# A change to a kernel

A Trainium2 kernel in Tile. Each change is traced through the code before it is run; then its result is given, and at the end why.

## The inputs

From the reference program:

~~~python
D_MODEL = 1024
BATCH = 1
SEQ = 512
DEPTH = 2
BLOCK = 128
EPS = 1e-6
HEAD_DIM = 64
SB_HEADS = 8
SW_HEADS = 8
SW_KV_HEADS = 2
SW_GROUP = SW_HEADS // SW_KV_HEADS
WINDOW = 128
SB_WIDTH = SB_HEADS * HEAD_DIM
SW_Q_WIDTH = SW_HEADS * HEAD_DIM
SW_KV_WIDTH = SW_KV_HEADS * HEAD_DIM
EVEN_SPLITS = [SB_WIDTH, SB_WIDTH, SB_WIDTH, SW_Q_WIDTH, SW_KV_WIDTH, SW_KV_WIDTH]
EVEN_IN_WIDTH = sum(EVEN_SPLITS)
EVEN_OUT_WIDTH = SB_WIDTH + SW_Q_WIDTH
REL_BUCKETS = 32
REL_MAX_DIST = 128
MLA_HEADS = 16
MLA_NOPE_DIM = 64
MLA_ROPE_DIM = 32
MLA_V_DIM = 64
MLA_Q_RANK = 384
MLA_KV_RANK = 256
MLA_DOWN_WIDTH = MLA_Q_RANK + MLA_KV_RANK + MLA_ROPE_DIM
ROPE_THETA = 10000.0
FFN_HIDDEN = -(-8 * D_MODEL // (3 * 256)) * 256
N_EVEN = (DEPTH + 1) // 2
N_ODD = DEPTH // 2
F32 = jnp.float32
DEPTH_2 = 1
MIX_DIM = D_MODEL
RWKV_HEADS = 8
RWKV_HEAD_DIM = 64
RWKV_DIM = RWKV_HEADS * RWKV_HEAD_DIM
LORA_W = 64
LORA_A = 64
LORA_G = 128
DIFF_HEADS = 4
DIFF_HEAD_DIM = 64
Q_BLOCK = 128
def setup_inputs(seed=0):
    out = dict(first_inputs(seed))
    for name, value in second_inputs(seed + 1).items():
        if name != "x":
            out[name + "_2"] = value
    return out
def setup_inputs(seed=0):
    import zlib
    import numpy as np
    out = dict(_drawn_inputs(seed))
    spreads = {}
    factors = {'even_sinks': 2.958,
     'mla_q_norm': 8.0,
     'mla_kv_norm': 7.014,
     'k_k_2': 8.0,
     'ln_x_b_2': 5.959,
     'lambda_q1_2': 4.301,
     'lambda_k1_2': 4.157,
     'lambda_q2_2': 5.789,
     'conv_b_2': 3.486}
    for name, (base, spread) in spreads.items():
        noise = np.random.default_rng([zlib.crc32(name.encode()), seed]).standard_normal(out[name].shape)
        drawn = base * np.exp(spread * noise) if base else spread * noise
        out[name] = __import__('jax').numpy.asarray(drawn.astype(out[name].dtype))
    for name, factor in factors.items():
        out[name] = (out[name] * factor).astype(out[name].dtype)
    return out
~~~

## The kernel

This version passes the check below. Parts that the changes do not touch are left out, as marked.

~~~python
import math
from contextlib import ExitStack
import numpy as np
import concourse.bass as bass
import concourse.tile as tile
from concourse import mybir
F32 = mybir.dt.float32
F32R = mybir.dt.float32r
I32 = mybir.dt.int32
AF = mybir.ActivationFunctionType
ALU = mybir.AluOpType
AX = mybir.AxisListType
# ... lines 13 to 26 left out
    def tile(self, shape, dtype, tag=None, name=None, bufs=None):
        self.n += 1
        return self.pools[(self.n - 1) % len(self.pools)].tile(shape, dtype, tag="p", name=name)
HALVES = slice(0, 256), slice(256, 512)
class Edge:
    def __init__(self, net):
        self.net, self.qs = net, [[], []]
        self.sums = net.pb[3].tile([128, S], F32, tag="p", name="sums")
# ... lines 35 to 45 left out
    def norm(self, i):
        net, nc, tt = self.net, self.net.nc, slice(2 * i, 2 * i + 2)
        n = len(self.qs[i])
        for j, q in enumerate(self.qs[i]):
            for t in (2 * i, 2 * i + 1):
                nc.tensor.matmul(self.sums[:, t:t + 1], q[:, t * 128:t * 128 + 128], net.ones[:, 0:1],
                                 start=j == 0 and t == 2 * i, stop=j == n - 1, skip_group_check=True)
        v = net.sm.tile([128, 2], F32, tag="v4", name="v4", bufs=4)
        nc.vector.tensor_scalar(out=v, in0=self.sums[:, tt], scalar1=1.0 / D, scalar2=1e-6, op0=ALU.mult, op1=ALU.add)
# ... lines 55 to 57 left out
    def spread(self, i):
        nc = self.net.nc
        ps = self.sums[:, 256:512]
        nc.tensor.matmul(ps, self.net.ones, self.dg[:, 2 * i:2 * i + 2, :].rearrange("p a b -> p (a b)"), start=True, stop=True)
        nc.scalar.copy(out=self.r[:, HALVES[i]], in_=ps)
class Net:
    def __init__(self, tc, A, stack, dbg=None):
# ... lines 65 to 67 left out
        self.wp = stack.enter_context(tc.tile_pool(name="wp", bufs=3))
        self.xp = stack.enter_context(tc.tile_pool(name="xp", bufs=1))
        self.sm = stack.enter_context(tc.tile_pool(name="sm", bufs=2))
        self.wk = stack.enter_context(tc.tile_pool(name="wk", bufs=2))
# ... lines 72 to 79 left out
        self.pb = [self.pool(stack, f"p{i}", n, PSUM) for i, n in enumerate((2, 3, 2, 1))]
    def banks(self, *ids):
        return Banks([self.pb[i] for i in ids])
    def load(self):
        nc, A = self.nc, self.A
        self.early = {}
        for k in range(NT):
            nc.sync.dma_start(out=self.x[k], in_=A["xT"][k])
            if k in (0, 2, 4):
                self.early[k // 2] = raw = self.wp.tile([128, 1024], F32, tag="raw", name="raw", bufs=3)
                nc.sync.dma_start(out=raw, in_=A["w_va"][k // 2])
        nc.sync.dma_start(out=self.ident, in_=A["ident"])
    def trig(self):
        nc = self.nc
        pos = self.xp.tile([128, S], I32, tag="xh0", name="posi")
# ... lines 95 to 117 left out
    def pool(self, stack, name, bufs=1, space=None):
        kw = {"reuse_waits": "tile"} if space is None else {"space": space}
        return stack.enter_context(self.tc.tile_pool(name=name, bufs=bufs, **kw))
    def chunk(self, ap, eng=None, raw=None, parts=None):
        nc, n = self.nc, ap.shape[-1]
        if raw is None:
            raw = self.wp.tile([128, 1024], F32, tag="raw", name="raw", bufs=3)
            nc.sync.dma_start(out=raw[:, :n], in_=ap)
        hi, lo = parts or [self.wp.tile([128, 1024], F32R, tag=n_, name=n_, bufs=2) for n_ in ("whi", "wlo")]
        nc.scalar.copy(out=hi[:, :n], in_=raw[:, :n])
# ... lines 128 to 157 left out
    def split(self, hi, lo, src, eng=None):
        self.nc.scalar.copy(out=hi, in_=src)
        (eng or self.nc.vector).tensor_sub(out=lo, in0=src, in1=f(hi))
    def prep(self, k, src, g, xh, xl, c=slice(0, S), tag="acc"):
        nc = self.nc
        src_, src, xh, xl = src, src[:, c], xh[:, c], xl[:, c]
        nc.scalar.activation(out=xh, in_=src, func=AF.Copy, scale=g)
        nc.vector.scalar_tensor_tensor(out=xl, in0=src, scalar=g, in1=f(xh), op0=ALU.mult, op1=ALU.subtract)
        self.squares(k, src_, c, tag)
    def rsqrt(self, v, shape, tag, tables=False):
# ... lines 168 to 171 left out
        if tables:
            nc.scalar.activation(out=t, in_=v, func=AF.Ln)
            nc.scalar.activation(out=y, in_=t, func=AF.Exp, scale=-0.5)
# ... lines 175 to 186 left out
    def bcast(self, psp, col, name, tag="r"):
# ... lines 188 to 195 left out
        nc.scalar.copy(out=r, in_=ps)
# ... lines 197 to 212 left out
    def even_attn(self):
        nc, A = self.nc, self.A
        with ExitStack() as st:
            pp = self.pool(st, "ea", 1)
            w2 = self.pool(st, "eaw", 2)
            pg, pz, pa, pv = [self.banks(i) for i in range(4)]
            self.load()
# ... lines 220 to 228 left out
            col, rbc = self.rms(pa, D, 1e-6, "rbc", "a")
# ... lines 230 to 233 left out
            for t in range(4):
                nc.scalar.activation(out=va[:, t, :], in_=pss[t], func=AF.Copy, scale=col[:, t:t + 1])
            R = slice(0, 64), slice(64, 128)
            def queries(wap, scale, tag):
# ... lines 238 to 240 left out
                nc.vector.scalar_tensor_tensor(out=qt, in0=psq, scalar=scale, in1=rbc, op0=ALU.mult, op1=ALU.mult)
                qq = [w2.tile([128, S], F32R, tag=f"{tag}q{e}", name="qq", bufs=EB[3] if tag == "b" else 2) for e in range(2)]
                ql = w2.tile([128, S], F32R, tag=tag + "l", name="ql", bufs=EB[tag == "b"])
                for e in range(2):
                    nc.scalar.copy(out=qq[e][R[e]], in_=qt[R[e]])
# ... lines 246 to 248 left out
            def keys(wap, pool, tag):
# ... lines 250 to 254 left out
                for e in range(2):
                    nc.scalar.copy(out=kk[e][R[e]], in_=kt[R[e]])
# ... lines 257 to 262 left out
            def sb_pair(p, qkt, es=""):
# ... lines 264 to 269 left out
                if es != "0":
                    outs[p] = pp.tile([128, S], F32, name=f"o{p}")
                    nc.scalar.copy(out=outs[p], in_=po)
            def sw_pair(p, q, es=""):
# ... lines 274 to 276 left out
                for e in [int(c) for c in es or "01"]:
                    self.sw_head(p + 4 * e, q[e], kb[e], vb, o, bias, (pa, "a"), (pz, "s") if p > 1 else (pa, "a"), w2)
# ... lines 279 to 290 left out
            nc.scalar.copy(out=vb, in_=pst)
            bias = self.sw_bias(pp, w2, pa)
# ... lines 293 to 308 left out
        return self.project_out([(pg, "g"), (pz, "s"), (pa, "a"), (pg, "g"), (pz, "s"), (pa, "a"), (pz, "s")], "w_outa", oh, ol, CUT[0])
    def sb_head(self, qk, tri, v, po, pz, w2):
# ... lines 311 to 315 left out
        for kb in (3, 2, 1, 0):
# ... lines 317 to 330 left out
            if kb == 3:
                parts, ws = (sp,), (tri_f, one_f)
            else:
# ... lines 334 to 337 left out
                parts, ws = (sh, sl), (tri_r, one_r)
            for part in parts:
# ... lines 340 to 343 left out
            later.append((kb, n, parts, ws[1]))
# ... lines 345 to 350 left out
    def sw_bias(self, pp, w2, pa):
# ... lines 352 to 359 left out
        ps = pa.tile([128, S], F32, tag="a", name="psbias")
# ... lines 361 to 369 left out
    def sw_head(self, h, q, k, vb, o, bias, pa, pb, w2):
        nc = self.nc
        za = pa[0].tile([128, S], F32, tag=pa[1], name="za")
        zb = pa[0].tile([128, S], F32, tag=pa[1], name="zb")
# ... lines 374 to 380 left out
        for n, z, a, b in blocks:
            nc.vector.tensor_tensor_reduce(out=s[:, a:a + b], in0=z, in1=bias[:, h, 256 - b:256], op0=ALU.add,
                                           op1=ALU.min, scale=1.0, scalar=BIG, accum_out=st[:, n:n + 1])
        nc.vector.tensor_scalar(out=st[:, 0:4], in0=st[:, 0:4], scalar1=self.nsink[:, h:h + 1], scalar2=None, op0=ALU.min)
        for n, z, a, b in blocks:
            nc.scalar.activation(out=s[:, a:a + b], in_=s[:, a:a + b], func=AF.Exp, scale=-1.0, bias=st[:, n:n + 1],
# ... lines 387 to 394 left out
        for lo, hi in ((0, 4), (4, 7)):
            pt = pb[0].tile([128, S], F32, tag=pb[1], name="pt")
            for i in range(lo, hi):
                nc.tensor.transpose(pt[:, (i - lo) * 128:(i - lo) * 128 + 128], s[:, where[i][2]:where[i][2] + 128], self.ident)
            eng = nc.vector.tensor_copy if lo else nc.scalar.copy
# ... lines 400 to 402 left out
        po = pb[0].tile([128, S], F32, tag=pb[1], name="pw")
# ... lines 404 to 407 left out
        nc.scalar.copy(out=o[r], in_=po[r])
    def project_out(self, banks, w, oh, ol, cut):
        v_, g_ = self.nc.vector, self.nc.gpsimd
# ... lines 411 to 415 left out
        with self.tc.tile_pool(name="po", bufs=1, side="right") as pw, self.tc.manual_schedule(engines={mybir.EngineType.PE}):
# ... lines 417 to 421 left out
            for i, c in enumerate(HALVES):
                for m in range(8):
                    p_, n_ = banks[(8 * i + m) % len(banks)]
                    ps = p_.tile([128, S], F32, tag=n_, name="pso")[:, 0:256]
                    if not i:
                        ws.append([pw.tile([128, n], F32R, name=f"w{j}{m}") for j in "hl"])
                        self.chunk(self.A[w][m][:, cut * 128:], g_ if m in PJL else None, None, ws[m])
# ... lines 429 to 442 left out
    def mla_attn(self):
        nc, A = self.nc, self.A
        with ExitStack() as st:
# ... lines 446 to 480 left out
            for half in range(2):
                hi, lo = self.chunk(A["w_mv"][half])
                for t in range(4):
# ... lines 484 to 488 left out
                    nc.scalar.activation(out=va[:, t, half * 512:half * 512 + 512], in_=ps, func=AF.Copy, scale=ckv[:, t:t + 1])
            psr = pg.tile([128, S], F32, tag="g", name="psr")
            nc.tensor.matmul(psr, sel, c, start=True, stop=True)
            for i in range(2):
                nc.scalar.copy(out=ke[0][i][64:128], in_=psr[64:128])
                nc.scalar.copy(out=ke[1][i][0:64], in_=psr[0:64])
# ... lines 495 to 525 left out
                    self.split(qp[0], qp[1], qt[:, 128:], nc.gpsimd if MQL[e] else None)
                    q.append((qt, *qp))
                po = pv.tile([128, S], F32, tag="o", name="po")
                for e in range(2):
                    c = slice((2 * p + e) * 64, (2 * p + e) * 64 + 64)
                    for b in range(4):
                        s, sm = self.scores(q[e], kt[e], b, mask, take, take)
                        n = 128 * b + 128
                        (nc.vector if b == 3 else nc.gpsimd).tensor_scalar(out=s[:, :n], in0=s[:, :n], scalar1=sm[:, 2:3], scalar2=None, op0=ALU.mult)
                        self.values(po[64 * e:64 * e + 64], lambda kb: va[:, kb, c], s, b, take, take)
                self.split(oh[p], ol[p], po)
        return self.project_out([(pg, "g"), (pt, "t"), (pg, "g"), (pz, "s"), (pt, "t"), (pz, "s")], "w_mo", oh, ol, CUT[1])
    def turns(self, where):
        n = dict.fromkeys(where, 0)
        def take(name, shape=[128, S], dtype=F32):
            p_, tag, bufs = where[name][n[name] % len(where[name])]
            n[name] += 1
            return p_.tile(shape, dtype, tag=tag, name=name, bufs=bufs)
        return take
    def scores(self, q, kt, b, table, ps, w2, total=None):
        nc = self.nc
        n = 128 * b + 128
        z = ps("z")
        s = w2("s")
        st = self.sm.tile([128, 4], F32, tag="smst", name="smst", bufs=4)
        if b and isinstance(q, tuple):
            c = slice(b * 128 - 128, b * 128)
            self.mm3(z[:, :n], q[1][:, c], q[2][:, c], kt[1][:, 0:n], kt[2][:, 0:n], True, True)
        else:
            if isinstance(q, tuple):
                q, kt = q[0], kt[0]
            nc.tensor.matmul(z[:, :n], q[:, b * 128:b * 128 + 128], kt[:, 0:n], start=True, stop=True)
        nc.vector.tensor_tensor_reduce(out=s[:, :n], in0=z[:, :n], in1=table[:, 512 - n:512], op0=ALU.add, op1=ALU.min,
                                       scale=1.0, scalar=3.0e38, accum_out=st[:, 0:1])
        nc.scalar.activation(out=s[:, :n], in_=s[:, :n], func=AF.Exp, scale=-1.0, bias=st[:, 0:1],
                             accum_out=st[:, 1:2] if total is None else total)
        if total is None:
            nc.vector.reciprocal(out=st[:, 2:3], in_=st[:, 1:2])
        return s, st
    def values(self, po, v, s, b, pt, w2):
        self.weighted(po, v, self.turned(s, b, pt, w2), b)
    def turned(self, s, b, pt, w2):
        nc = self.nc
        n = 128 * b + 128
        t = pt("t")
        for kb in range(b + 1):
            c = slice(kb * 128, kb * 128 + 128)
            nc.tensor.transpose(t[:, c], s[:, c], self.ident)
        w = w2("w")
        (nc.scalar.copy if b % 2 else nc.vector.tensor_copy)(out=w[:, :n], in_=t[:, :n])
        return w
    def weighted(self, po, v, w, b):
        nc = self.nc
        for kb in range(b + 1):
            nc.tensor.matmul(po[:, b * 128:b * 128 + 128], v(kb), w[:, kb * 128:kb * 128 + 128], start=kb == 0, stop=kb == b)
    def parts4(self, t, piece, eng=None):
        T = [], []
        for i in range(2):
            hi, lo = piece(), piece()
            self.split(hi, lo, t[:, 2 * i:2 * i + 2, :], eng)
            T[0].append(hi)
            T[1].append(lo)
        return T
    def product(self, ps, w, t, start):
        for j in range(2):
            c = ps[:, 256 * j:256 * j + 256]
            for k in range(4):
                o = 512 * j + 128 * k
                (wh, wl), (th, tl) = [p[:, o:o + 128] for p in w], [p[k // 2][:, k % 2, :] for p in t]
                first = start and j == 0 and k == 0
                for n, (l, r) in enumerate(((wh, th), (wh, tl), (wl, th))):
                    self.nc.tensor.matmul(c, l, r, start=first and n == 0, stop=k == 3 and n == 2, skip_group_check=True)
    def sevenths(self, w, npairs, T, pool, w2, banks, place, done, at, after):
        nc = self.nc
        v_, g_, s_ = nc.vector, nc.gpsimd, nc.scalar
        two = lambda t: t.rearrange("p (a b) -> p a b", a=2)
        raws = self.turns({"r": [(self.wp, "raw", 3)] * 3 + [(pool, "raw", RAWS)] * RAWS,
                           "h": [(self.wp, "whi", 2)] * 2 + [(pool, "whi", 1)] * W3,
                           "l": [(self.wp, "wlo", 2)] * 2 + [(pool, "wlo", 1)] * W3})
        def load(p, b):
# ... lines 606 to 611 stand in the diff
            return hi, lo
        ahead = []
        def first(a11):
            p1 = banks.tile([128, S], F32, name="p1")
            self.product(p1, parts(a11), T[0], True)
            s1 = w2.tile([128, S], F32, tag="s1", name="s1", bufs=AHEAD + 1)
            s_.copy(out=s1, in_=p1)
            return p1, s1
        for p in range(AHEAD):
            ahead.append(first(load(p, 0)))
            at(p)
        for p in range(AHEAD):
            self.product(ahead[p][0], parts(load(p, 1), g_ if p in APL else None), T[1], False)
            at(AHEAD + p)
# ... lines 626 to 663 stand in the diff
    def ffn(self, i, edge):
        nc, A = self.nc, self.A
        v_, g_ = nc.vector, nc.gpsimd
        with ExitStack() as st:
            pp = self.pool(st, "ff", 1)
            w2 = self.pool(st, "ffw", 2)
            pw = st.enter_context(self.tc.tile_pool(name="ffr", bufs=1, side="right"))
            pg = self.banks(*FFB[i])
            place = lambda n: pp.tile([128, 4, 256], F32R if n != "y" else F32, tag="a", name=n, bufs=2 * ROUND + 2)
            own = iter([(pp, f"t{j}") for j in range(12)] + [(self.xp, f"x{n}{k}") for k in range(8) for n in "hl"])
            def piece():
                p_, tag = next(own)
                return p_.tile([128, 2, 256], F32R, tag=tag, name="t")
            y = [place("y") for _ in range(4)]
            def scaled(q):
                c = HALVES[q // 2]
                for k in range(4):
                    kk = k + 4 * (q % 2)
                    g = self.col(f"ffn_norm{i}", kk)
                    if q in YP:
                        nc.scalar.activation(out=y[q][:, k, :], in_=self.x[kk][:, c], func=AF.Copy, scale=g)
                        g_.tensor_tensor(out=y[q][:, k, :], in0=y[q][:, k, :], in1=edge.r[:, c], op=ALU.mult)
                    else:
                        v_.scalar_tensor_tensor(out=y[q][:, k, :], in0=self.x[kk][:, c], scalar=g, in1=edge.r[:, c], op0=ALU.mult, op1=ALU.mult)
            T = []
            with self.tc.high_priority(HP):
                for q in range(2):
                    scaled(q)
                    T.append(self.parts4(y[q], piece, g_ if q in TPL else None))
# ... lines 693 to 704 stand in the diff
                T.append(self.parts4(t4, piece, g_ if 6 in TPL else None))
            def at(n):
                if n == ATN[0]:
                    edge.norm(1)
                if n == ATN[1]:
                    edge.spread(1)
            parts = {}
            hs, cs = {}, {}
            def places(p):
                cs[p] = c = w2.tile([128, 3, 2, 256], F32, tag="c", name="c", bufs=1)
                return [c[:, q] for q in range(3)]
            def done(p, q, ps):
                if q == 0:
                    hs[p] = w2.tile([128, 4, 256], F32, tag="h", name="h", bufs=1)
                    gate, up, r, eng = ps[:, 0:256], ps[:, 256:512], 0, v_
                elif p == NF // 2 - 1:
                    gate, up, r, eng = cs[p][:, q - 1, 0, :], cs[p][:, q - 1, 1, :], q, v_
                elif q == 2:
                    gate, up, r, eng = cs[p][:, :, 0, :], cs[p][:, :, 1, :], slice(1, 4), g_
                else:
                    return
                h = hs[p][:, r, :]
                nc.scalar.activation(out=h, in_=gate, func=AF.Silu)
                eng.tensor_tensor(out=h, in0=h, in1=up, op=ALU.mult)
                if p not in parts:
                    parts[p] = place("ah"), place("al")
                if p == NF // 2 - 1:
                    self.split(parts[p][0][:, r, :], parts[p][1][:, r, :], h)
                elif q == 2:
                    self.split(*parts[p], hs[p])
            def down(a, b, ahead=0):
                flat = lambda t, e: t[:, 2 * e:2 * e + 2, :].rearrange("p a b -> p (a b)")
                w = A[f"w_dn{i}"]
                jobs = []
                for m in range(8):
                    ps = pg.tile([128, S], F32, tag="g", name="pd")
                    jobs.append((m, ps, self.chunk(w[m][:, 256 * a:256 * b])))
                    def part(ps, wm, p):
                        for e in range(2):
                            c = slice(256 * (p - a) + 128 * e, 256 * (p - a) + 128 * e + 128)
                            self.mm3(ps, wm[0][:, c], wm[1][:, c], flat(parts[p][0], e), flat(parts[p][1], e),
                                     p == a and e == 0, p == b - 1 and e == 1)
                    for p in range(a, b - 1):
                        part(ps, jobs[-1][2], p)
                    if m < ahead - 1:
                        continue
                    for m_, ps, wm in jobs:
                        part(ps, wm, b - 1)
                        v_.tensor_tensor(out=self.x[m_], in0=self.x[m_], in1=ps, op=ALU.add)
                    jobs = []
            n = 0
            with self.tc.manual_schedule(engines={mybir.EngineType.PE}):
                steps = self.sevenths(A[f"w_gu{i}"], NF // 2, T, pw, w2, pg, places, done, at, edge.last.ins)
                next(steps)
            rest()
            for p, _ in enumerate(steps):
                if p and p % ROUND == 0:
                    down(p - ROUND, p)
                    n = p
            if i == 0:
                self.trig()
            if not i or FAST[1]:
                self.tables()
            down(n, NF // 2, 2)
    def squares(self, k, src, c=slice(0, S), tag="acc"):
        nc = self.nc
        if k == 0:
            if c.start == 0:
                self.acc = self.sm.tile([128, S], F32, tag=tag, name="acc", bufs=1)
            nc.scalar.activation(out=self.acc[:, c], in_=src[:, c], func=AF.Square)
        else:
            t = self.wk.tile([128, S], F32, tag="sqt", name="sqt")[:, c]
            nc.scalar.activation(out=t, in_=src[:, c], func=AF.Square)
            return nc.gpsimd.tensor_add(out=self.acc[:, c], in0=self.acc[:, c], in1=t)
    def bridge(self, psp):
        nc = self.nc
        gg = self.sm.tile([128, 8], F32, name="gg", bufs=1)
        nc.vector.tensor_tensor(out=gg, in0=self.col("final_norm", 0, 8), in1=self.col("ln_pre", 0, 8), op=ALU.mult)
        xh = [self.xp.tile([128, S], F32R, tag=f"xh{k}", name=f"xh{k}") for k in range(NT)]
        xl = [self.xp.tile([128, S], F32R, tag=f"xl{k}", name=f"xl{k}") for k in range(NT)]
        acc2 = self.sm.tile([128, S], F32, tag="rq", name="acc2", bufs=1)
        for k in range(NT):
            self.prep(k, self.x[k], gg[:, k:k + 1], xh[k], xl[k])
            gf = self.col("final_norm", k)
            if k == 0:
                nc.scalar.activation(out=acc2, in_=self.x[k], func=AF.Square, scale=gf)
            else:
                t = self.wk.tile([128, S], F32, tag="sqt", name="sqt")
                nc.scalar.activation(out=t, in_=self.x[k], func=AF.Square, scale=gf)
                nc.gpsimd.tensor_add(out=acc2, in0=acc2, in1=t)
        got = {}
        def norms():
# ... lines 797 to 800 left out
            rf = got["rf"] = self.rsqrt(vf, [128, 4], "rf", FAST[1])
# ... lines 802 to 807 left out
        def keep(ks):
            if ks[0] == 0:
                got["b"] = self.bcast(psp, got["rf"], "rkv")
                self.hsp = self.A["scratch"].tile([NT, 128, S], F32, tag="hsp", name="hsp", bufs=1)
            for k in ks:
                nc.scalar.activation(out=self.x[k], in_=self.x[k], func=AF.Copy, scale=self.col("final_norm", k))
                nc.gpsimd.tensor_tensor(out=self.x[k], in0=self.x[k], in1=got["b"], op=ALU.mult)
# ... lines 815 to 828 left out
    def sigmoid(self, out, ps, bias, pool=None):
        nc = self.nc
        nc.scalar.activation(out=out, in_=ps, func=AF.Tanh, scale=0.5, bias=bias)
        (pool or nc.gpsimd).tensor_scalar(out=out, in0=out, scalar1=0.5, scalar2=0.5, op0=ALU.mult, op1=ALU.add)
    def block2_attn(self):
        nc, A = self.nc, self.A
        v_, g_, s_, t_ = nc.vector, nc.gpsimd, nc.scalar, nc.tensor
        with ExitStack() as st:
# ... lines 837 to 860 left out
            pb = [pp.tile([128, S + 1], F32, tag=f"pb{i}", name=f"pb{i}") for i in range(2)]
            e2 = [pp.tile([128, 8, 65], F32, tag=f"e2{i}", name=f"e2{i}") for i in range(2)]
            for i in range(2):
                g_.memset(pb[i][:, 0:1], 0.0)
                g_.memset(e2[i][:, :, 0:1], 1.0)
# ... lines 866 to 881 left out
            def shift(m, out, ps):
                b = pb[m % 2]
                v_.tensor_tensor(out=b[:, 1:], in0=ps, in1=rbc, op=ALU.mult)
                s_.activation(out=out, in_=b[:, 1:], func=AF.Copy, scale=omm[:, m:m + 1])
# ... lines 886 to 889 left out
            def decays(t):
# ... lines 891 to 902 left out
                s_.activation(out=E2[:, :, 1:65], in_=sw.rearrange("p (c t) -> p c t", t=64), func=AF.Exp, scale=-DECAY)
                s_.activation(out=sw, in_=sw, func=AF.Exp, scale=DECAY)
                v_.tensor_copy(out=dcs[:, t, :], in_=E2[:, :, 64])
            def project(t, name, m, mid=None, bufs=2):
                T[t][name] = w2.tile([128, S], F32, tag=name, name=name, bufs=bufs)
                shifted(m + t, T[t][name], g_ if name in WP else None, mid)
            def norm1(t):
                d = T[t]
                kk = d["kk"] = w2.tile([128, S], F32, tag="kk", name="kk")
                s_.activation(out=kk, in_=d["k"], func=AF.Square, scale=self.col("k_k", t))
# ... lines 913 to 919 left out
                s_.copy(out=rnb, in_=rn.rearrange("p (b e) -> p b e", e=2).unsqueeze(3).to_broadcast([128, 4, 2, 64]))
            def norm2(t):
# ... lines 922 to 931 left out
                g_.tensor_scalar(out=aa, in0=aa, scalar1=self.col("k_a", t), scalar2=oka[:, t:t + 1], op0=ALU.mult, op1=ALU.add)
# ... lines 933 to 940 left out
                g_.tensor_tensor(out=r, in0=r, in1=k, op=ALU.mult)
# ... lines 942 to 945 left out
                for x in range(2):
                    g_.tensor_tensor(out=bh[:, :, 1 - x, :], in0=B4[:, :, x, :], in1=dc[:, :, x, :], op=ALU.mult)
                g_.tensor_tensor(out=kh, in0=K, in1=dc, op=ALU.mult)
# ... lines 949 to 951 left out
            def turn(t, name):
# ... lines 953 to 959 left out
                if name == "v":
                    s_.copy(out=vt[:, :, c], in_=pt)
                    return
                for x in range(2):
                    h0 = slice(64 * (x ^ (name == "bh")), 64 * (x ^ (name == "bh")) + 64)
                    s_.copy(out=bkt[h0, x::2, c], in_=pt[h0])
# ... lines 966 to 975 left out
            def within(t, ii):
                for i in ii:
# ... lines 978 to 986 left out
                    for b in range(2):
                        u = slice(64 - 64 * par + 32 * b, 96 - 64 * par + 32 * b)
                        src = l_[u, :, 64 - 64 * par + 32 * b:96 - 64 * par + 32 * b]
                        if b:
                            g_.tensor_scalar(out=G[u, 2 * t + e::8, :], in0=src, scalar1=1.0, scalar2=None, op0=ALU.mult)
                        else:
                            s_.copy(out=G[u, 2 * t + e::8, :], in_=src)
# ... lines 994 to 1004 left out
            def diff_v(half):
                pss = [p_.tile([128, 2, 256], F32, tag=n_, name="psdv") for p_, n_ in ((pz, "s"), (ptp, "t"))]
                for c in range(2):
                    hi, lo = self.chunk(A["w_dv"][2 * half + c], g_)
# ... lines 1009 to 1017 left out
                for t in range(4):
                    s_.activation(out=dv[:, t, half * 256:half * 256 + 256], in_=pss[t // 2][:, t % 2, :], func=AF.Copy, scale=rc[:, t:t + 1])
# ... lines 1020 to 1033 left out
            with self.tc.manual_schedule(engines={mybir.EngineType.PE}):
# ... lines 1035 to 1043 left out
                s_.activation(out=wa[0:64], in_=wa[0:64], func=AF.Tanh)
# ... lines 1045 to 1064 left out
                for i in range(4, 8):
                    diff_qk(i, g_)
# ... lines 1067 to 1073 left out
            g_.tensor_scalar(out=zero.rearrange("p (a b) -> p a b", a=4), in0=self.ident.unsqueeze(1).to_broadcast([128, 4, 128]),
# ... lines 1075 to 1078 left out
            def rest():
# ... lines 1080 to 1083 left out
                for i in range(2):
                    S2.append(self.xp.tile([128, 4, 2, 64], F32, tag=f"xh{i}", name=f"S{i}"))
                    g_.memset(S2[i], 0.0)
# ... lines 1087 to 1098 left out
            def chunk_in(c):
# ... lines 1100 to 1106 left out
                s_.copy(out=uv2[V, c % 2, :], in_=vt[V, cp, :])
            def chunk_out(c):
# ... lines 1109 to 1112 left out
                s_.copy(out=y2[V, cp % 2, :], in_=banks[c][V])
                if par:
                    bv, y = yv(bv2, cp), yv(y2, cp)
                    g_.tensor_tensor(out=bv, in0=vt[:, cp, :].rearrange("p (h v) -> p h v", v=64),
                                     in1=bon[:, cp, :].unsqueeze(2).to_broadcast([128, 8, 64]), op=ALU.mult)
                    g_.tensor_tensor(out=y, in0=y, in1=bv, op=ALU.add)
                    self.group_norm(y)
            def norm_out(cp):
# ... lines 1121 to 1123 left out
                for t in range(4):
                    s_.activation(out=yr[t][:, cp * 128:cp * 128 + 128], in_=pt[:, t, :], func=AF.Identity,
                                  scale=self.col("ln_x_w", t), bias=self.col("ln_x_b", t))
# ... lines 1127 to 1133 left out
            with self.tc.manual_schedule(engines={mybir.EngineType.PE}):
# ... lines 1135 to 1137 left out
                for t in range(4):
                    for _, lo, hi in half:
                        g_.memset(TT[t][hi, :, :, 0:32], 0.0)
                        v_.tensor_copy(out=TT[t][lo, :, :, 0:32], in_=tT[lo, :, 2 * t:2 * t + 2, :])
                        s_.copy(out=TT[t][hi, :, :, 32:64], in_=tT[hi, :, 2 * t:2 * t + 2, :])
# ... lines 1143 to 1149 left out
                for hh in range(2):
                    ps = ((pg, pv)[hh]).tile([128, 4, 4, 32], F32, tag="go"[hh], name="psi")
                    corner(ps, hh, 2, lambda o, par, cp, h: t_.matmul(o, lm(par, cp, h)[half[par][1], half[par][0] + 32:half[par][0] + 64],
                                                                      tN[half[par][1], cp, h, :], start=True, stop=True),
                           lambda par, p: (s_.copy if par else v_.tensor_copy)(out=pm[half[par][2], :, 4 * hh:4 * hh + 4, :], in_=p))
                fill(VF[0], values1)
                for hh in range(2):
                    ps = pc.tile([128, 4, 4, 32], F32, tag="c", name="psi2")
                    corner(ps, hh, 1, lambda o, par, cp, h: t_.matmul(o, pm[half[par][2], cp, h, :], tT[half[par][2], cp, h, :], start=True, stop=True),
                           lambda par, p: [(s_.copy if par else v_.tensor_copy)(out=TT[2 * hh + i][half[par][1], :, :, 32:64], in_=p[:, :, 2 * i:2 * i + 2, :])
# ... lines 1160 to 1162 left out
                for c in range(8):
# ... lines 1164 to 1175 left out
                    for g in range(2):
# ... lines 1177 to 1179 left out
                        (s_.copy if g else v_.tensor_copy)(out=uv[U, 256 * g:256 * g + 256], in_=pu[U])
# ... lines 1181 to 1185 left out
                    if c < 7:
# ... lines 1187 to 1189 left out
                        for e in range(2):
# ... lines 1191 to 1193 left out
                            else:
                                old = S2[c % 2][E[e], :, e, :]
                                g_.tensor_tensor(out=new, in0=old, in1=dcs[E[e], :, c:c + 1].to_broadcast([64, 4, 64]), op=ALU.mult)
# ... lines 1197 to 1211 left out
            for t in range(4):
# ... lines 1213 to 1215 left out
                self.split(mh[t], ml[t], yr[t], g_ if t in SPL else v_)
# ... lines 1217 to 1234 left out
            def product(m, ps):
                for i, (k, (hi, lo)) in enumerate(sorted(enumerate(weights(m)), key=lambda k: KORD.index(k[0]))):
                    self.mm3(ps, hi, lo, mh[k], ml[k], i == 0, i == 7)
            first, ws = [], []
            def early():
                dvt = pp.tile([128, 2, 1024], F32R, tag="dv", name="wk")
                own = [None, None, [pp.tile([128, 1056], F32R, tag=f"bk{i}", name="wk")[:, 0:1024] for i in (2, 3)], (dvt[:, 0, :], dvt[:, 1, :])]
                ws.extend(self.chunk(A["w_gu2"][m], None, None, own[m]) for m in range(NFIRST))
            def after(i, mid):
# ... lines 1244 to 1252 left out
            self.post(self.take, product, mh, ml, "ln_post", lambda m: mo[m // 2][:, m % 2, :], 2, weights,
                      lambda k, c: self.prep(k, self.x[k], self.col("ln_ffn_pre", k), xh[k], xl[k], c, "rkv"), early, after)
        return xh, xl, first
    def post(self, take, product, yh, yl, gname, spare, nh, kept, then, early=lambda: None, after=lambda i, mid: mid()):
# ... lines 1257 to 1259 left out
        for m in range(8 - nh):
            ps = take("o")
            product(m, ps)
            q = self.wk.tile([128, S], F32, tag="sqt", name="sqt") if m else self.sm.tile([128, S], F32, tag="acc", name="acc", bufs=1)
            nc.scalar.activation(out=q, in_=ps, func=AF.Square)
            nc.scalar.activation(out=mo[m], in_=ps, func=AF.Copy, scale=self.col(gname, m))
# ... lines 1266 to 1271 left out
        sums = take("n")
# ... lines 1273 to 1275 left out
        def spread(i):
            ps = take("o")[:, 0:256]
            nc.tensor.matmul(ps, self.ones, dg[:, 2 * i:2 * i + 2, :].rearrange("p a b -> p (a b)"), start=True, stop=True)
            nc.scalar.copy(out=r[:, halves[i]], in_=ps)
        def half(i, at={}):
            c, qs, n = halves[i], [sq], 0
            for m, w in zip(range(8 - nh, 8), ws):
# ... lines 1283 to 1290 left out
                nc.scalar.activation(out=mo[m][:, c], in_=ps, func=AF.Copy, scale=self.col(gname, m))
                qs.append(q)
            return qs
        def norm(i, qs):
            tt = slice(2 * i, 2 * i + 2)
            for j, q in enumerate(qs):
                for t in (2 * i, 2 * i + 1):
                    nc.tensor.matmul(sums[:, t:t + 1], q[:, t * 128:t * 128 + 128], self.ones[:, 0:1],
                                     start=j == 0 and t == 2 * i, stop=j == nh, skip_group_check=True)
            v = self.sm.tile([128, 2], F32, tag="v4", name="v4", bufs=4)
            nc.vector.tensor_scalar(out=v, in0=sums[:, tt], scalar1=1.0 / D, scalar2=1e-6, op0=ALU.mult, op1=ALU.add)
# ... lines 1302 to 1309 left out
        with self.tc.manual_schedule(engines={mybir.EngineType.PE}):
# ... lines 1311 to 1314 left out
            after(0, lambda: spread(1))
            update(halves[1])
            after(1, lambda: None)
    def lam(self, w2, c8):
# ... lines 1319 to 1322 left out
        for i in range(2):
            t = self.wk.tile([128, S], F32, tag="sqt", name="lamt")
            nc.vector.tensor_tensor_reduce(out=t[:, 0:64], in0=lv[:, 128 * i:128 * i + 64], in1=lv[:, 128 * i + 64:128 * i + 128],
                                           op0=ALU.mult, op1=ALU.add, scale=1.0, scalar=0.0, accum_out=d[:, i:i + 1])
# ... lines 1327 to 1330 left out
    def inverse32(self, pp, G):
        v_ = self.nc.vector
        two = lambda t: (t[:, 0:1024].rearrange("p (a b) -> p a b", b=32),
                         t.rearrange("p (d q) -> p d q", d=2)[:, :, 0:512].rearrange("p d (a b) -> p d a b", b=32))
        L, Ld = two(pp.tile([128, 1056], F32, tag="bk0", name="Lb"))
        X, Xd = two(pp.tile([128, 1056], F32, tag="bk1", name="Xb"))
# ... lines 1337 to 1374 left out
    def diff_heads(self, dq, dk, dv, dist2, lam, take, pt, done):
        nc = self.nc
        n4 = [(h, b) for h in range(4) for b in BORD[h]]
        sc, ws, po, sums, late = {}, {}, {}, {}, []
        halves = slice(0, 64), slice(64, 128)
        def scale(h):
            nc.gpsimd.tensor_scalar(out=dist2[h % 2], in0=dist2[(h + 1) % 2], scalar1=0.25, scalar2=None, op0=ALU.mult)
        def squares(h):
            e = self.sm.tile([128, 4], F32, tag="deps", name="deps")
            nc.vector.scalar_tensor_tensor(out=e, in0=sums[h], scalar=1e-5 / (1.0 - LAM_INIT) ** 2, in1=sums[h], op0=ALU.mult, op1=ALU.mult)
# ... lines 1385 to 1391 left out
        for i in range(16 + LAG[1]):
            if i < 16:
                h, b = n4[i]
                n = 128 * b + 128
                if i % 4 == 0:
                    sums[h] = self.sm.tile([128, 4], F32, tag="dsum", name="dsum")
                sb = sums[h][:, b:b + 1]
                (s0, _), (s1, a1) = [self.scores(dq[h][r], dk[h][r], b, dist2[h % 2], take, take, sb if r.start == 0 else None) for r in halves]
                nc.vector.scalar_tensor_tensor(out=a1[:, 3:4], in0=a1[:, 2:3], scalar=lam, in1=sb, op0=ALU.mult, op1=ALU.mult)
                nc.vector.scalar_tensor_tensor(out=s0[:, :n], in0=s1[:, :n], scalar=a1[:, 3:4], in1=s0[:, :n], op0=ALU.mult, op1=ALU.subtract)
                sc[i] = s0
                if i % 4 == 3 and h < 3:
                    scale(h + 1)
# ... lines 1405 to 1410 left out
            if j >= 0:
# ... lines 1412 to 1415 left out
                if j % 4 == 3:
                    self.acc = self.sm.tile([128, S], F32, tag="acc", name="osq", bufs=1)
                    nc.scalar.activation(out=self.acc, in_=po[h], func=AF.Square)
                    nc.scalar.activation(out=dq[h], in_=po[h], func=AF.Copy, scale=-1.0)
# ... lines 1420 to 1427 left out
    def conv_ffn(self, xh, xl, first, out):
        nc, A = self.nc, self.A
        with ExitStack() as st:
# ... lines 1431 to 1435 left out
            pb = [pp.tile([128, S + 2], F32, name=f"pb{i}") for i in range(3)]
# ... lines 1437 to 1439 left out
            for b in pb:
                nc.gpsimd.memset(b[:, 0:2], 0.0)
            n = 0
            for k in range(NF):
                y = []
                for j in range(2):
# ... lines 1446 to 1451 left out
                    b = pb[n % 3]
# ... lines 1453 to 1455 left out
                    nc.scalar.activation(out=t, in_=b[:, 2:], func=AF.Identity, scale=cw(2, m), bias=cw(3, m))
# ... lines 1457 to 1464 left out
            def kept(m):
                w, at = [], 0
                for i, (a, b) in enumerate(cuts):
                    if i == 2:
                        hi, lo = self.chunk(A["w_dn2"][m][:, a:b])
                        parts = [(hi, lo, b - a)]
                    else:
                        raw = self.wp.tile([128, 1024], F32, tag="raw", name="raw", bufs=3)
                        nc.sync.dma_start(out=raw[:, :b - a], in_=A["w_dn2"][m][:, a:b])
                        parts = []
                        for j in range(2):
# ... lines 1476 to 1478 left out
                            parts.append((hi, lo, n))
                    w += [(hi[:, j:j + 128], lo[:, j:j + 128]) for hi, lo, n in parts for j in range(0, n, 128)]
# ... lines 1481 to 1500 left out
def tiles(w, cols=None):
# ... lines 1502 to 1511 left out
    I = {k: np.asarray(v) for k, v in I.items()}
# ... lines 1513 to 1548 left out
    vec("rot_c", np.where(cosrow, np.float32(math.pi / 2), 0.0).astype(np.float32))
    vec("mla_q_norm", I["mla_q_norm"][0])
    vec("mla_kv_norm", I["mla_kv_norm"][0])
    wd = I["mla_w_down"][0]
    r32 = np.arange(32)
    sw = (r32 + 16) % 32
    o["w_mdn"] = tiles(wd[:, np.concatenate([384 + np.arange(256), 640 + np.concatenate([r32, sw, r32, sw]), np.arange(384)])])
    uq = I["mla_w_uq"][0]
    n64 = np.arange(64)
    rot = np.concatenate([64 + r32, 64 + sw])
    idx = np.concatenate([96 * h + (np.concatenate([n64, rot]) if h % 2 == 0 else np.concatenate([rot, n64])) for h in range(16)])
    o["w_mq"] = np.ascontiguousarray(tiles(uq[:, idx]).reshape(8, 2, 128, 384).transpose(0, 2, 1, 3).reshape(8, 128, 768))
    ukv = I["mla_w_ukv"][0]
    hk = np.concatenate([128 * h + n64 for h in range(16)])
    o["w_mk"] = np.ascontiguousarray(tiles(ukv[:, hk]).reshape(2, 4, 128, 256).transpose(0, 2, 1, 3).reshape(2, 128, 1024))
    wv = ukv[:, hk + 64]
    o["w_mv"] = np.concatenate([ktiles(wv[:, :512], 2), ktiles(wv[:, 512:], 2)])
    o["w_mo"] = tiles(I["mla_w_o"][0])
    for i in range(2):
        o[f"w_gu{i}"] = pairs(I["ffn_w_gate"][i], I["ffn_w_up"][i])
        o[f"w_dn{i}"] = tiles(I["ffn_w_down"][i])
    i = np.arange(128)
    vec("final_norm", I["final_norm"])
    vec("ln_pre", I["ln_attn_pre_2"][0])
    R = 512
    ocol = np.concatenate([3 * R + np.arange(256)] + [np.arange(R) + R * i for i in range(3)])
    dcol = []
    for h in range(4):
        dcol += [1792 + 128 * h + i, 1792 + 512 + 128 * h + i]
    w2_ = I["w_in_2"][0]
    o["w_in2"] = tiles(w2_[:, np.concatenate([ocol] + dcol)])
    o["w_dv"] = np.concatenate([ktiles(w2_[:, 2816:3072], 4), ktiles(w2_[:, 3072:], 4)])
    vec("mu", I["mu_shift_2"][0][ocol])
    o["w_lora"] = np.concatenate([I["w_decay_up_2"][0], I["w_iclr_up_2"][0]])
    o["w_gup"] = I["w_gate_up_2"][0]
    vec("w_decay0", I["w_decay0_2"][0])
    vec("w_iclr0", I["w_iclr0_2"][0])
    vec("k_k", I["k_k_2"][0])
    vec("k_a", I["k_a_2"][0])
    vec("r_k", I["r_k_2"][0].reshape(512))
    vec("ln_x_w", I["ln_x_w_2"][0])
    vec("ln_x_b", I["ln_x_b_2"][0])
    o["lam"] = np.concatenate([I[f"lambda_{n}_2"][0] for n in ("q1", "k1", "q2", "k2")])
    vec("subln", I["diff_subln_2"][0])
    o["w_out2"] = tiles(I["w_out_2"][0])
    vec("ln_post", I["ln_attn_post_2"][0])
    vec("ln_ffn_pre", I["ln_ffn_pre_2"][0])
    gu = np.empty((2 * NF, 128, 1024), w.dtype)
    gu[0::2], gu[1::2] = tiles(I["w_up_2"][0][:, :FF]), tiles(I["w_up_2"][0][:, FF:])
    o["w_gu2"] = gu
    inter = np.concatenate([np.arange(128) + 128 * (k + NF * j) for k in range(NF) for j in range(2)])
    cc = [I["conv_w_2"][0][j] for j in range(3)] + [I["conv_b_2"][0]]
    o["cconv"] = np.ascontiguousarray(np.concatenate([c[inter].reshape(2 * NF, 128).T for c in cc], axis=1))
    o["w_dn2"] = tiles(I["w_down_2"][0])
    vec("ln_ffn_post", I["ln_ffn_post_2"][0])
    vec("headsel", np.concatenate([(i < 64), (i >= 64)]).astype(np.float32))
    o["cv"] = np.ascontiguousarray(np.concatenate(cols, axis=1))
    o.update(constants())
    return o
def constants():
    c = {}
    q, k = np.arange(128)[:, None], np.arange(512)[None, :]
    d = (q + 384 - k).astype(np.float32)
    c["dist"] = np.where(d >= 0, d / 4, np.float32(1e33)).astype(np.float32)
    c["scanmask"] = (np.arange(512) % 64 != 0).astype(np.float32)
    ss, tt = np.arange(128)[:, None] % 64, np.arange(128)[None, :]
    c["lmask"] = np.stack([np.where(tt < 64, ss <= tt, ss < tt - 64), np.where(tt < 64, ss < tt, ss <= tt - 64)], axis=1).astype(np.float32)
    c["cmask"] = np.where(k > 384 + q, BIG, 0.0).astype(np.float32)
    i = np.arange(128)
    c["ropesel"] = ((i[:, None] % 32 == i[None, :] % 32) & (i[:, None] < 64)).astype(np.float32)
    c["ident"] = np.eye(128, dtype=np.float32)
    j, k = np.arange(128)[:, None], np.arange(128)[None, :]
    c["tri"] = np.concatenate([-(j >= k).astype(np.float32), -np.ones((128, 128), np.float32)], axis=1)
    i = np.arange(384)
    rel = 255 - i
    valid = (rel >= 0) & (rel < 128)
    r0 = np.maximum(rel, 1).astype(np.float32)
    large = 16 + (np.log(r0 / np.float32(16)) / np.float32(math.log(8)) * np.float32(16)).astype(np.int32)
    bucket = np.where(rel < 16, np.maximum(rel, 0), np.minimum(large, 31))
    c["onehot"] = ((np.arange(32)[:, None] == bucket[None, :]) & valid[None, :]).astype(np.float32)
# ... lines 1629 to 1635 stand in the diff
HP = 100
EDGE = 1
TPL = (4,)
AHEAD = 3
PJL = ()
PJN = (1, 3)
ATN = (0, 1)
ROUND = 3
EB = (2, 2, 1, 1, 7)
VF = (3, 2, 2, 2)
WARM = (13,)[0]
MG = (1, 0, 2, 3, 3)
PLACES = (0, 0, 1, 1, 0, 0)
FFB = ((0, 0, 1, 1, 1, 2, 2), (0, 0, 1, 1, 1, 2, 2))
NAT = (3, 9, 2)
NFIRST = (4,)[0]
OORD = (0, 1, 5, 6, 2, 3, 4)
KORD = (4, 5, 6, 0, 1, 2, 3, 7)
TAIL = (1,)
U = (0, 1, 2, 3)
V = (3, 2, 1, 0)
BORD = (U, U, U, U)
MKL = (1, 1)
MQL = (1, 1)
ORD = 'k1 b1 s0 k2 q1 k3 s1 q2 b2 b3 q3 s2 s3'
DONE = [4, 0, 1, 5, 2, 3, 6, 7]
ON_DVE = (11, 15)
SPL = (2, 3)
FILLS = (2, 2, 1, 6, 6, 0, 0)
LAG = (2, 3)
WP = ()
SLOTS = [["", "", "", "", "decays", "norm1 next keep:0123"],
         ["late keep:45", "turn:v keep:67", "", "within:0 within:1 norm1", "turn:bh bonus", "turn:kh within:2 within:3 next"],
         ["late", "turn:v", "", "within:0 within:1", "within:2 within:3 bonus", "turn:bh turn:kh"]]
CUT = (5, 5)
NEWT = 1
FAST = (0, 0, 0, 1)
POOL = (1, 3, 5, 7)
def build(tc, A, out):
    with ExitStack() as st:
        A["scratch"] = st.enter_context(tc.tile_pool(name="scratch", bufs=2, space=DRAM))
        net = Net(tc, A, st)
        net.ffn(0, net.even_attn())
        net.ffn(1, net.mla_attn())
        net.conv_ffn(*net.block2_attn(), out)
def kernel(**inputs):
    import concourse.bacc as bacc
    from concourse.bass_utils import run_bass_kernel_spmd
    nc = bacc.Bacc("TRN2", target_bir_lowering=False, num_devices=1)
    arrays = layout(inputs)
    A = {n: nc.dram_tensor(n, a.shape, mybir.dt.from_np(a.dtype), kind="ExternalInput").ap() for n, a in arrays.items()}
    out = nc.dram_tensor("outT", (NT, 128, S), F32, kind="ExternalOutput").ap()
    with tile.TileContext(nc, schedule_with_timeline_sim=True) as tc:
        build(tc, A, out)
    r = run_bass_kernel_spmd(nc, [arrays], core_ids=[0])
    return np.ascontiguousarray(r.results[0]["outT"].reshape(D, S).T).reshape(1, S, D)
~~~

## The check

Each version is built for the chip and then run in the instruction-level simulator with its race detector on. The run must end, and the outputs must be finite and agree with the reference within bounds. A version can fail by a data race, a semaphore race, a deadlock, NaN or inf, wrong values, a read of memory that it has not written, or a refusal by the build. The simulator fills memory that was never written with NaN and refuses most reads of bytes that still belong to an earlier tile. Tile gives a tile its slot at its first write; tiles of one tag take their slots in the order in which the code first writes them, while other ready work may be reordered; a deadlock over slots is found when the kernel is built.

## Change 1, to the kernel above

~~~diff
--- before.py
+++ after.py
@@ -606,6 +606,13 @@
             raw = raws("r", [128, 1024], F32)
             nc.sync.dma_start(out=raw, in_=w[p, b])
             return raw
+        def fetch(p):
+            own = [load(p, b) for b in (0, 1)] if p >= AHEAD else [None, None]
+            p1, p2, p4, p3 = [load(p, b) for b in (2, 0, 1, 2)]
+            with self.tc.issue_after(after):
+                for out, term in ((p1, w[p, 3]), (p2, p1), (p3, w[p, 0]), (p4, p2)):
+                    g_.dma_start(out=out, in_=term, accum_op=ALU.add)
+            return own + [p1, p2, p4, p3, load(p, 3)]
         def parts(t, eng=None):
             hi, lo = raws("h", [128, 1024], F32R), raws("l", [128, 1024], F32R)
             self.split(hi, lo, t, eng)
@@ -626,38 +633,35 @@
         yield
         B11, B21, T1, T2, B22, T3, T4 = T
         last = lambda: None
+        got = fetch(0)
         for p in range(npairs):
-            a11, a12, a21, a22 = [load(p, b) for b in range(4)]
-            sums = [pool.tile([128, 1024], F32, tag=f"s{i}", name="s") for i in range(2)]
-            with self.tc.issue_after(after):
-                g_.tensor_add(out=sums[0], in0=a21, in1=a22)
-                g_.tensor_sub(out=sums[1], in0=sums[0], in1=a11)
+            a11, a12, p1_, p2_, p4_, p3_, a22 = got
             p1, s1 = ahead[p] if p < AHEAD else first(a11)
             last()
             if p >= AHEAD:
                 self.product(p1, parts(a12), B21, False)
-            g_.tensor_sub(out=a21, in0=a11, in1=a21)
-            g_.tensor_sub(out=a12, in0=a12, in1=sums[1])
             done(p, 0, p1)
             c = place(p)
             m5 = w2.tile([128, S], F32, tag="m5", name="m5", bufs=1)
             u = w2.tile([128, S], F32, tag="u", name="u", bufs=1)
             pb = banks.tile([128, S], F32, name="pb")
-            self.product(pb, parts(sums[0]), T1, True)
-            s_.copy(out=m5, in_=pb)
+            self.product(pb, parts(p1_), T1, True)
+            s_.activation(out=m5, in_=pb, func=AF.Copy, scale=-1.0)
             pa = banks.tile([128, S], F32, name="pa")
-            self.product(pa, parts(sums[1]), T2, True)
-            v_.tensor_tensor(out=u, in0=s1, in1=pa, op=ALU.add)
-            self.product(pb, parts(a12), B22, False)
+            self.product(pa, parts(p2_), T2, True)
+            v_.tensor_tensor(out=u, in0=s1, in1=pa, op=ALU.subtract)
+            self.product(pb, parts(p4_), B22, False)
             v_.tensor_tensor(out=c[0], in0=two(u), in1=two(pb), op=ALU.add)
             done(p, 1, None)
-            self.product(pa, parts(a21), T3, False)
-            v_.tensor_tensor(out=c[2], in0=two(s1), in1=two(pa), op=ALU.add)
+            if p + 1 < npairs:
+                got = fetch(p + 1)
+            self.product(pa, parts(p3_), T3, False)
+            v_.tensor_tensor(out=c[2], in0=two(pa), in1=two(s1), op=ALU.subtract)
             g_.tensor_tensor(out=c[2], in0=c[2], in1=two(m5), op=ALU.add)
             done(p, 3, None)
             def last(p=p, a22=a22, pa=pa, s1=s1, c=c):
                 self.product(pa, parts(a22), T4, False)
-                v_.tensor_tensor(out=c[1], in0=two(s1), in1=two(pa), op=ALU.add)
+                v_.tensor_tensor(out=c[1], in0=two(pa), in1=two(s1), op=ALU.subtract)
                 done(p, 2, None)
             yield
         last()
@@ -693,12 +697,12 @@
             def rest():
                 t1, t2, t3, t4 = [place("y") for _ in range(4)]
                 scaled(2)
-                v_.tensor_sub(out=t1, in0=y[2], in1=y[0])
+                v_.tensor_sub(out=t1, in0=y[0], in1=y[2])
                 T.append(self.parts4(t1, piece, g_ if 2 in TPL else None))
                 scaled(3)
-                v_.tensor_sub(out=t2, in0=y[3], in1=t1)
+                v_.tensor_add(out=t2, in0=y[3], in1=t1)
                 T.append(self.parts4(t2, piece, g_ if 3 in TPL else None))
-                g_.tensor_sub(out=t3, in0=y[3], in1=y[2])
+                g_.tensor_sub(out=t3, in0=y[2], in1=y[3])
                 T.append(self.parts4(y[3], piece, g_ if 4 in TPL else None))
                 T.append(self.parts4(t3, piece, g_ if 5 in TPL else None))
                 g_.tensor_sub(out=t4, in0=y[1], in1=t2)
@@ -1629,7 +1633,7 @@
     c["maskrow"] = np.where(valid, 0.0, BIG).astype(np.float32)
     return c
 W3 = 1
-RAWS = 4
+RAWS = 6
 PJW = 3
 APL = ()
 YP = ()
~~~

### Trace

1. Hunks in order.
 - Hunk 1 adds `fetch(p)`. It makes 5 or 7 raw tiles through `raws("r")` and issues four accumulating DMAs on the Pool queue, under `issue_after(after)`.
 - Hunk 2 calls `fetch(0)` before the loop and `fetch(p + 1)` inside trip p, before `parts(p3_)`. It drops the tags `s0`/`s1` and four Pool operations, and changes signs in m5, u, c[2] and c[1].
 - Hunk 3 changes the signs of t1, t2 and t3.
 - Hunk 4 sets `RAWS = 6`, which lengthens the "r" rotation and the ring `raw` in `pool`.

2. Algebra. `w[p, 0..3]` are a11, a12, a21, a22. The accumulates give P1 = a21+a22, P2 = a11+P1, P3 = a21+a11, P4 = a12+P2. The right-hand sides are T1 = B11-B12, T2 = B22+T1, T3 = B12-B22, T4 = B21-T2.
 - c[0] = a11·B11 - P2·T2 + P1·T1 + P4·B22 = a11·B12 + a12·B22.
 - c[2] = P2·T2 + P3·T3 - a11·B11 - P1·T1 = a21·B12 + a22·B22.
 - c[1] = P2·T2 + P3·T3 + a22·T4 - a11·B11 = a21·B11 + a22·B21.
 All three are the wanted blocks, so the signs agree.

3. Is each accumulating DMA legal? They are issued as `g_.dma_start(..., accum_op=ALU.add)`. The Trainium skill's DMA page says accumulation belongs to the GpSimd software path. Shapes are [128, 1024] F32 on both sides, with no cast. The same page warns that an accumulate beside another access to its bytes loses data unless the earlier DMA's semaphore is waited on. Here the initial load, the accumulate and the `parts` read all touch one tile, as does the chain p1 → p2 → p4, so Tile tracks these as data dependences and places the waits. The DRAM source `w` is only read.

4. Are the `None` entries read? For p < 3, `own` is `[None, None]`. a11 is used only in the `else first(a11)` branch and a12 only under `if p >= AHEAD`. Neither reads None.

5. PSUM operands. `v_.tensor_tensor(out=u, in0=s1, in1=pa, ...)` and `in0=two(pa), in1=two(s1)` each take one PSUM input. m5 copies pb with scale -1 before P4's product reaches pb. u reads pa before P3 is added. These hold.

6. Space. Two tags of 4096 bytes go and two `raw` buffers of 4096 bytes come. The net is zero.

7. Raw slots within sevenths. The "r" rotation has 3 tiles in `wp` and 6 in `pool`, so tile k lies in `wp` when k mod 9 < 3. The ahead loads are tiles 0..5. fetch(0) makes 6..10, fetch(1) 11..15, fetch(2) 16..20, fetch(3) 21..27. For p ≥ 3, fetch(p) starts at 21 + 7(p-3). When fetch(p+1) is written, p3_(p) and a22(p) are still unread; with 7 new tiles that makes 9, exactly the rotation. Its last tile replaces p4_(p), which the code has already split. The sevenths stream alone does not block.

8. `down` also uses `wp`. After the trips p = 3, 6 and 9 the ffn loop calls `down(p - ROUND, p)`, and `self.chunk(...)` takes `wp` "raw" (3 buffers), then `wp` "whi" and "wlo" (2 each). Formerly only a22(p) was held over that call. Now a22(p) and all of fetch(p+1) are held. Can down's first raw tile, d0, get a slot?

9. p = 3. Held are 27 (a22 of 3) and 28..34. Tiles 27, 28, 29 are mod 0, 1, 2, so all three `wp` slots are taken. The "h" rotation is `wp`, `wp`, `pool`. Its count so far is 6+4+5+5+7 = 27, so trip 4's parts(a11) is h27 (`wp`), parts(a22) h28 (`wp`), parts(a12) h29 (`pool`). h27 and h28 stand behind down's "whi" tiles. h29 lies in the other ring, whose previous user h26 was consumed by trip 3's P3 product. Its split may be scheduled early and free tile 29. d0 then has a slot, so this call can escape.

10. p = 6. fetch(7) is 49..55 and a22(6) is 48. Only 54 and 55 lie in `wp`; 47, p3_(6), is already split. One slot is free.

11. p = 9. FFN_HIDDEN = 2816, so NF = 22 and npairs = 11; fetch(10) runs and makes 70..76. Its a11 and a12 are 70, 71; P1, P2, P4 are 72, 73, 74; P3 is 75 and a22 is 76. 72, 73, 74 are mod 0, 1, 2. All three `wp` raw slots hold P1, P2, P4 of trip 10, first written before d0 because they come earlier under the same tag.

12. Which of those can be released without down? The h count at trip 10 is 27 + 6·7 = 69: a11 is h69 (`wp`), a22(9) h70 (`wp`), a12 h71 (`pool`), P1 h72 (`wp`), P2 h73 (`wp`), P4 h74 (`pool`). P1 and P2 need `wp` "whi" tiles behind down's. P4 needs h74 in `pool`, where "whi" has `W3 = 1` buffer, and h71 comes first. h71 is freed only by `self.product(p1, parts(a12), B21, False)`. That accumulates into p1 after `first(a11)`, whose parts are h69, a `wp` "whi" behind down's tiles.

13. The cycle closes. d0 raw waits for P1, P2 or P4. The nearest, P4, waits for h74, then h71's release, then the a11 product, then h69, then down's own "whi", which is copied from d0 raw. The escape of step 9 is absent, since the tile in the pool-side split sits second in a one-buffer ring. No reordering permitted by the tag order breaks this.

14. Remaining place: the final `down(n, NF // 2, 2)` comes after `last()`, when no raw tile is held. It adds nothing.

15. Weighing. Algebra, operands, space and accumulate ordering hold. The prefetch across `down(6, 9)` in the first ffn leaves the three shared `wp` raw slots unreleasable, on every schedule that keeps tag order. A slot deadlock found during the build is the expected result.

Verdict before the run: it deadlocks (chance of passing: 6 in 100).

### Result

The version deadlocked.

~~~text
DeadlockException: Deadlock detected!
Tile posi_5796 (needed by I-5797, InstDMACopy from kernel.py::95) is waiting for a slot of tag 'xh0' of pool 'xp' (bufs=1); all of that tag's slots are held by t_2710.
Tile raw_5327 (needed by I-5328, InstDMACopy from kernel.py::125) is waiting for a slot of tag 'raw' (without tag= or offset=, a tile's tag is its name) of pool 'wp' (bufs=3); all of that tag's slots are held by r_5282, r_5284, r_5286.
Tile h_5696 (needed by I-5698, InstTensorCopy from kernel.py::159) is waiting for a slot of tag 'whi' of pool 'ffr' (bufs=1); all of that tag's slots are held by h_5598.
If the tiles on a line above must be live at the same time, raise bufs= for their tag or give some of them another tag.
  line 1692, in kernel: with tile.TileContext(nc, schedule_with_timeline_sim=True) as tc:
~~~

## Trying a fix

Steps 11 to 13 found this fault. The message fits them: `raw_5327` is `down`'s first raw tile, `r_5282`, `r_5284` and `r_5286` are P1, P2 and P4 of trip 10, and `h_5696` waiting behind `h_5598` is h74 behind h71.

~~~diff
--- before.py
+++ after.py
@@ -654,5 +654,5 @@
             v_.tensor_tensor(out=c[0], in0=two(u), in1=two(pb), op=ALU.add)
             done(p, 1, None)
-            if p + 1 < npairs:
+            if p + 1 < npairs and (p == 0 or p % ROUND):
                 got = fetch(p + 1)
             self.product(pa, parts(p3_), T3, False)
@@ -665,4 +665,6 @@
                 done(p, 2, None)
             yield
+            if p and p % ROUND == 0 and p + 1 < npairs:
+                got = fetch(p + 1)
         last()
     def ffn(self, i, edge):
~~~

After trips 3, 6 and 9 the next fetch now follows `down`, so only a22(p) is held over that call, as before the change. At most one of three `wp` raw slots is then taken. The late fetch needs 8 of 9 rotation tiles, and the other trips keep their prefetch. No space is added. The risk left is a fault that the build hid: a race or a wrong value around the accumulating DMAs, which have not yet run. Chance of passing: 82 in 100.

The patched version passed the check.

The patched version passed, so moving trips 4, 7 and 10's fetch past `down` cures the deadlock; it was not run on a chip. It gives up the prefetch on those three trips and keeps the rest. Both hunks ran together, so neither is proven alone, nor is it shown that trips 4 and 7 needed the move. Both ffn calls share these lines, so no other place needs mending.

## Why change 1 failed

A tile waits for a free slot of its tag, and tiles of one tag are first written in code order; the message and the stated check give this rule. Before the change the four loads stood at the loop top, after the caller's `down`. Only `a22` was then held over that call, in at most one of the three `wp` raw slots.

On a chip. The build stops while the instructions are being ordered, so no program exists and nothing reaches a chip.

The trace in hindsight. Steps 11 to 13 decided the case, and the message bears them out. `trig` is called only for `i == 0`, so the waiting `posi` tile places the stop in the first ffn. Step 1 is wrong on `t2`: hunk 3 flips the signs of `t1` and `t3`, but `t2` keeps its value, since y[3] - (y[2] - y[0]) equals y[3] + (y[0] - y[2]). Step 2 uses the right formula, so nothing else in the trace rests on that slip.

The recount agrees with steps 9 and 10: at p = 3 tile 29 can be split through h29, and at p = 6 only 54 and 55 lie in `wp`. The pass supports the sign algebra, the accumulating DMAs and the space sum, since all of them stay in the patched version. Step 3 took it that Tile orders the accumulates; the race detector raised no objection in the passing run.

To carry over. When a prefetch is moved ahead of a call that draws on the same pool tags, list which tiles hold each shared slot at every such call, and follow what has to run to free one. Here two of the three calls had a way out and the third had none.
